# Normalised input projection, gated convolutions, state-space mixing and output projection

A Trainium2 kernel in Tile, and a series of changes to it. Each change is traced through the code, then its result is given.

`phase_project` forms the input projection by seven products over quadrants (`PRODS`), with each operand split into a high and a low `F32R` part and two passes over the token columns. For each work item but the last TensorE accumulates into PSUM tiles of tags `bank0` to `bank3`, `evac` moves the sums into SBUF rows, and deferred functions in `bg` and `later` run convolutions, gates and stores to DRAM tiles. `row(i, ...)` first calls `flush(i)`, so deferred work with that tag is issued before the row gets a new tile. `last_pair` computes the last work item with four plain products while the output weights are loaded and split, and `phase_mix` does the chunked state-space part and the output projection. The kernel has no hand-written semaphores: Tile orders tile accesses and gives a tile its slot at its first write, once the slot's earlier tile is released.

## The inputs

The reference program's inputs, by name, type and shape:

~~~text
x_prompt: float32 [1, 2048, 1024]
x_sample: float32 [1, 64, 1024]
state_conv_a: float32 [1, 1, 2, 1024]
state_conv_b: float32 [1, 1, 3, 2048]
state_ssm: float32 [1, 1, 16, 64, 128]
c_prompt: float32 [1, 1024]
c_sample: float32 [1, 1024]
w_mod: float32 [1, 1024, 3072]
b_mod: float32 [1, 3072]
norm_in_w: float32 [1, 1024]
w_in: float32 [1, 1024, 7184]
conv_a_w: float32 [1, 3, 1024]
norm_a_w: float32 [1, 1024]
conv_b_w: float32 [1, 4, 2048]
conv_b_b: float32 [1, 2048]
dt_bias: float32 [1, 16]
a_log: float32 [1, 16]
d_skip: float32 [1, 16]
norm_b_w: float32 [1, 1024]
w_out: float32 [1, 2048, 1024]
norm_f_w: float32 [1024]
~~~

## The kernel

This version passes the check below. Parts that the changes do not touch are left out, as marked.

~~~python
from collections import deque
from contextlib import ExitStack
import concourse.bass as bass
import concourse.tile as tile
from concourse import mybir
from concourse._compat import with_exitstack
F32 = mybir.dt.float32
F32R = mybir.dt.float32r
AF = mybir.ActivationFunctionType
ALU = mybir.AluOpType
D = 1024
NP_TOK = 2048
NS_TOK = 64
NTOK = NP_TOK + NS_TOK
KT = D // 128
NCH = 17
NH = 16
EPS = 1e-5
PASS = ((0, 512, ((0, 512),)), (1024, 544, ((0, 272), (272, 272))))
PRODS = ("A11", "S1", "S2", "S4", "S3", "A12", "A22")
COL_B, COL_C, COL_H, COL_G, COL_Z, COL_X, COL_DT = 0, 1024, 2048, 3072, 4096, 5120, 7168
@with_exitstack
# ... lines 23 to 29 left out
):
    nc = tc.nc
    PE, ACT, DVE, POOL, SP = nc.tensor, nc.scalar, nc.vector, nc.gpsimd, nc.sync
# ... lines 33 to 35 left out
    def tile_rows(ap):
        return ap.rearrange("k (t p) -> (k t) p", p=128)
    def pool(stack, name, bufs=1, **kw):
        return stack.enter_context(tc.tile_pool(name=name, bufs=bufs, **kw))
    dram = pool(ctx, "dram", space=bass.MemoryType.DRAM)
    xb_d = dram.tile([NCH, 128, 2, 8, 128], F32, tag="xb_d", name="xb_d")
    z_d = dram.tile([NCH, 128, 8, 128], F32, tag="z_d", name="z_d")
    va_d = dram.tile([NCH, 128, 8, 128], F32, tag="va_d", name="va_d")
    r_d = dram.tile([NCH * NH, 128], F32, tag="r_d", name="r_d")
    g_d = dram.tile([2, D], F32, tag="g_d", name="g_d")
    vb_d = dram.tile([128, 8, NS_TOK], F32, tag="vb_d", name="vb_d")
    s0_d = dram.tile([128, D], F32, tag="s0_d", name="s0_d")
    hs_d = dram.tile([128, KT, 1088], F32, tag="hs_d", name="hs_d")
    const = pool(ctx, "const")
    cst = const.tile([128, 256], F32, tag="cst", name="cst")
    ident, umask = cst[:, 0:128], cst[:, 128:256]
    ones = const.tile([128, 128], F32, tag="ones", name="ones")
    par = const.tile([128, 128], F32, tag="par", name="par")
    ini = const.tile([128, 80], F32, tag="ini", name="ini")
    stash = const.tile([128, 128], F32, tag="stash", name="stash")
    scol = const.tile([128, KT, 2], F32, tag="scol", name="scol")
    bcol = const.tile([128, KT, 2], F32, tag="bcol", name="bcol")
    cvec = const.tile([128, 2, KT], F32, tag="cvec", name="cvec")
    dcol = const.tile([128, 8], F32, tag="dcol", name="dcol")
    dt_t = const.tile([128, NCH, NH], F32, tag="dt_t", name="dt_t")
    acum = const.tile([128, NCH, NH], F32, tag="acum", name="acum")
    dend = const.tile([128, NCH, NH], F32, tag="dend", name="dend")
    cdec = const.tile([128, NCH, NH], F32, tag="cdec", name="cdec")
    rbs = const.tile([128, 1], F32, tag="rbs", name="rbs")
    mhalf = const.tile([128, 1], F32, tag="mhalf", name="mhalf")
    stats = pool(ctx, "stats", bufs=4)
    def ca_w(k, t):
        return par[:, k * 8 + t:k * 8 + t + 1]
    def na_w(t):
        return par[:, 24 + t:25 + t]
    def cb_w(k, t):
        return par[:, 32 + k * 16 + t:33 + k * 16 + t]
    def cb_b(t):
        return par[:, 96 + t:97 + t]
    def nb_w(t):
        return par[:, 112 + t:113 + t]
    def rsqrt_mean(ss, n, out):
        ms = stats.tile([128, 1], F32, tag="ms", name="ms")
        DVE.tensor_scalar(out=ms[:n], in0=ss, scalar1=1.0 / D, scalar2=EPS, op0=ALU.mult, op1=ALU.add)
        POOL.tensor_tensor(out=out, in0=ms[:n], in1=mhalf[:n], op=ALU.pow)
    wo = {}
    def phase_project():
# ... lines 83 to 86 left out
        def bank(no=None):
            if no is None:
                no = ring.pop(0)
                ring.append(no)
            return psum.tile([128, 512], F32, tag=f"bank{no}", name=f"bank{no}")
        for no in range(8):
            bank(no)
        lp = pool(stack, "lp", bufs=1, reuse_waits="tile")
        hs1 = pool(hstack, "hs1", bufs=1, side="right", reuse_waits="tile")
        raws = [hs1.tile([128, KT, 256], F32, tag=f"raw{i}", name=f"raw{i}") for i in range(2)]
        carry_b = lp.tile([128, 16, 3], F32, tag="carry_b", name="carry_b")
        carry_a = lp.tile([128, 8, 2], F32, tag="carry_a", name="carry_a")
        wdt = lp.tile([128, 12, 48], F32R, tag="wdt", name="wdt")
        bg, later, now = deque(), deque(), [0]
        def push(cost, fn, tags=(), ready=0):
            bg.append((ready, cost, frozenset(tags), fn))
        def after(fn, tags=(), wait=1):
            later.append((now[0] + wait, frozenset(tags), fn))
# ... lines 105 to 111 left out
        def run_bg(credit):
            while bg and credit > 0 and bg[0][0] <= now[0]:
                item = bg.popleft()
                item[3]()
                credit -= item[1]
            return credit
        def flush(tag=None):
            def mine(tags):
                return tag is None or tag in tags
            while True:
                hit = [x for x in later if mine(x[1])]
                if hit:
                    later.remove(hit[0])
                    hit[0][2]()
                elif any(mine(x[2]) for x in bg):
                    bg.popleft()[3]()
                else:
                    return
        def row(i, shape, name):
            flush(i)
            return (hs1 if 2 <= i <= 5 else lp).tile(shape, F32, tag=f"row{i}", name=name)
        for i in (0, 1, 6, 7, 2, 3, 4, 5):
            row(i, [128, 1094], f"row{i}_")
        hq = {}
        def h_tile(q, half):
            p = hs1 if q in ("A11", "A12", "A22") else hs2[0]
            hq[q] = [p.tile([128, 4, half], F32R, tag=f"{kind}{q}", name=f"{kind}{q}") for kind in ("hi", "lo")]
            return hq[q]
        def split(src, hi, lo):
            ACT.copy(out=hi, in_=src)
            DVE.tensor_tensor(out=lo, in0=src, in1=hi.bitcast(F32), op=ALU.subtract)
        hs2 = []
        for q in ("A11", "A12", "A22"):
            h_tile(q, 544)
        def load_rows(chunks, rows):
            out = []
            for i, (c, r) in enumerate(zip(chunks, rows)):
                t = row(r, [128, D], "xt")
                n = 128 if c < 16 else 64
                SP.dma_start(out=t[:n], in_=x_prompt[c * 128:c * 128 + 128, :] if c < 16 else x_sample)
                out.append((i * 128, n, t))
            return out
        def x_sums(xs, ss, i0=0, i1=4):
            for i, (off, n, t) in list(enumerate(xs))[i0:i1]:
                for h in range(2):
                    junk = lp.tile([128, 544], F32, tag="junk", name="junk")
                    ACT.activation(out=junk[:n, 0:512], in_=t[:n, h * 512:(h + 1) * 512], func=AF.Square,
                                   accum_out=ss[:n, i, h:h + 1])
        def x_ss():
            return stats.tile([128, 4, 2], F32, tag="ss", name="ss", bufs=2)
        def x_scale(xs, ss):
            w, n = len(xs), xs[0][1]
            ms = stats.tile([128, 4], F32, tag="ms4", name="ms4", bufs=2)
            DVE.tensor_tensor(out=ms[:n, 0:w], in0=ss[:n, 0:w, 0], in1=ss[:n, 0:w, 1], op=ALU.add)
            DVE.tensor_scalar(out=ms[:n, 0:w], in0=ms[:n, 0:w], scalar1=1.0 / D, scalar2=EPS, op0=ALU.mult, op1=ALU.add)
            POOL.tensor_tensor(out=ms[:n, 0:w], in0=ms[:n, 0:w], in1=mhalf[:n].to_broadcast([n, w]), op=ALU.pow)
            for i, (off, m, t) in enumerate(xs):
                DVE.tensor_scalar(out=t[:m], in0=t[:m], scalar1=ms[:m, i:i + 1], scalar2=None, op0=ALU.mult)
        def turn_x(xs, k):
            pt = bank()
            for off, n, t in xs:
                PE.transpose(pt[:, off:off + n], t[:n, k * 128:(k + 1) * 128], ident[:n, :n])
            return pt
        SRC = ((0, 0), (0, 1), (0, 0), (1, 1), None, (1, 0), (1, 0))
        wstate = {}
        def w_load(g):
            if g >= len(work):
                return
            raw = raws[g % 2] = hs1.tile([128, KT, 256], F32, tag=f"raw{g % 2}", name="raw")
            col = work[g][0]
            SP.dma_start(out=raw, in_=w_in[:, col:col + 256].rearrange("(k p) f -> p k f", p=128))
            wstate[g] = {"raw": raw, "w": {}}
        def quarter(raw, i, j):
            return raw[:, 4 * i:4 * i + 4, 128 * j:128 * j + 128]
        def sub(out, a, b):
            DVE.tensor_tensor(out=out, in0=a, in1=b, op=ALU.subtract)
        def w_src(g, j):
            st = wstate[g]
            return st["t3"] if SRC[j] is None else quarter(st["raw"], *SRC[j])
        def w_hi(g, j):
            w = lp.tile([128, 2, 4, 128], F32R, tag=f"w{j}", name=f"w{j}")
            wstate[g]["w"][j] = w
            ACT.copy(out=w[:, 0], in_=w_src(g, j))
        def w_lo(g, j):
            w = wstate[g]["w"][j]
            sub(w[:, 1], w_src(g, j), w[:, 0].bitcast(F32))
            st = wstate[g]
            raw = st["raw"]
            b11, b12, b21, b22 = (quarter(raw, *ij) for ij in ((0, 0), (0, 1), (1, 0), (1, 1)))
            if j == 0:
                st["t3"] = lp.tile([128, 4, 128], F32, tag="t3", name="t3")
# ... lines 203 to 208 left out
        W_COST = (2.1, 1.4, 0.7, 0.7, 0.7, 1.4, 0.7)
        def segs(o, n, base, gap):
            if o + n <= 1024:
                return [(base + o, 0, n)]
            m = max(0, 1024 - o)
            return ([(base + o, 0, m)] if m else []) + [(base + gap + o + m, m, n - m)]
        def product(p, g, s):
            q = PRODS[s]
            w = wstate[g]["w"][s]
            hi, lo = hq[q]
            for u, (o, n) in enumerate(PASS[p][2]):
                ps = banks[u][{0: "x", 1: "y", 2: "x", 3: "y", 4: "x", 5: "z", 6: "x"}[s]]
                for k in range(4):
                    for i, (a, h) in enumerate(((0, hi), (0, lo), (1, hi))):
                        PE.matmul(ps[:, 0:n], w[:, a, k, :], h[:, k, o:o + n],
                                  start=(s in (0, 1, 5) and k == 0 and i == 0), stop=(k == 3 and i == 2), skip_group_check=True)
        banks = {}
        def open_banks(p, g, s):
            for u in range(len(PASS[p][2])):
                b = banks.setdefault(u, {})
                if s == 0:
                    b["x"] = bank(g % 2 if p == 0 else u)
                elif s == 1:
                    b["y"] = bank(2 if p == 0 else 2 + u)
                elif s == 5:
                    b["z"] = bank(3 if p == 0 else 2 + u)
        keep = {}
        def evac(p, g, s):
            half = PASS[p][1]
            kind = work[g][1]
            if s < 3:
                keep[s] = lp.tile([128, 544], F32, tag=f"keep{s}", name=f"keep{s}")
            for u, (o, n) in enumerate(PASS[p][2]):
                b = banks[u]
                if s < 3:
                    ACT.copy(out=keep[s][:, o:o + n], in_=b["y" if s == 1 else "x"][:, 0:n])
                    continue
                f, ps, other, o2 = {3: (1, "y", 2, o), 4: (1, "x", 1, half + o), 5: (0, "z", 0, o), 6: (0, "x", None, half + o)}[s]
                r = kind["rows"][f]
                for col, m0, m in segs(o2, n, kind["base"], kind["gap"]):
                    if other is None:
                        ACT.copy(out=r[:, col:col + m], in_=b[ps][:, m0:m0 + m])
                    else:
# ... lines 252 to 258 left out
        def z_pair(t0):
            kind = {"base": 0, "gap": 0}
            def begin(p):
                kind["rows"] = [row(f, [128, 1088], "z_row") for f in range(2)]
            def done(p, f):
                t, n, r = t0 + f, 2 * PASS[p][1], kind["rows"][f]
                def dst(c0, c1, m):
                    return z_d[c0:c1, :, t, 0:m].rearrange("c p t -> p c t")
                def fin():
                    ACT.activation(out=r[:, 0:n], in_=r[:, 0:n], func=AF.Silu)
                    spill(dst, r, p, 0)
                after(fin, (f,))
            kind.update(begin=begin, done=done)
            return COL_Z + t0 * 128, kind
        def x_pair(t0):
            kind = {"base": 3, "gap": 3}
            def begin(p):
                kind["rows"] = []
                for f in range(2):
                    r, t = row(2 + f, [128, 1094], "raw_row"), t0 + f
                    kind["rows"].append(r)
                    if p == 0:
                        POOL.memset(r[:, 0:3], 0.0)
                    else:
                        POOL.tensor_copy(out=r[:, 0:3], in_=carry_b[:, t, :])
                        POOL.tensor_copy(out=r[:, 1027:1030], in_=ini[:, 16:64].rearrange("p (s t) -> p s t", t=16)[:, :, t])
            def done(p, f):
                t, r = t0 + f, kind["rows"][f]
                n = 1091 if p else 1024
                if t < 8:
                    half, slot = t // 4, t % 4
                else:
                    g = (t - 8) % 4
                    half, slot = g // 2, (4 if t < 12 else 6) + g % 2
                def dst(c0, c1, m):
                    return xb_d[c0:c1, :, half, slot, 0:m].rearrange("c p t -> p c t")
                held = {}
                tags = (2 + f, 4 + f)
                def first():
                    held["acc"] = row(4 + f, [128, 1094], "acc")
                    DVE.tensor_scalar(out=held["acc"][:, 0:n], in0=r[:, 0:n], scalar1=cb_w(0, t), scalar2=None, op0=ALU.mult)
                    if p == 0:
                        POOL.tensor_copy(out=carry_b[:, t, :], in_=r[:, 1024:1027])
                    else:
                        st = stash[:, 0:96].rearrange("p (q s t) -> p q s t", q=2, s=3)
                        POOL.tensor_copy(out=st[:, 0, :, t], in_=r[:, 1024:1027])
                        POOL.tensor_copy(out=st[:, 1, :, t], in_=r[:, 1091:1094])
                    for k in (3, 2, 1):
                        bg.appendleft((0, 1.3, frozenset(tags), lambda k=k: tap(k)))
                def tap(k):
                    acc = held["acc"]
                    DVE.scalar_tensor_tensor(out=acc[:, 0:n], in0=r[:, k:k + n], scalar=cb_w(k, t),
                                             in1=acc[:, 0:n], op0=ALU.mult, op1=ALU.add)
                    if k == 3:
                        after(fin, (4 + f,))
                def fin():
                    acc = held["acc"]
                    ACT.activation(out=acc[:, 0:n], in_=acc[:, 0:n], func=AF.Silu, bias=cb_b(t), scale=1.0)
                    spill(dst, acc, p, 3)
                push(0.7, first, (2 + f,))
            kind.update(begin=begin, done=done)
            return COL_X + t0 * 128, kind
        def a_pairs(t0):
            held = {}
            def c_begin(p):
                kc["rows"] = held["c"] = [row(f, [128, 1094], "c_row") for f in range(2)]
# ... lines 325 to 337 left out
                def first():
                    DVE.tensor_tensor(out=u[:, 2:1026], in0=u[:, 2:1026], in1=c[:, 0:1024], op=ALU.mult)
                    if p:
                        DVE.tensor_tensor(out=u[:, 1028:1092], in0=u[:, 1028:1092], in1=c[:, 1026:1090], op=ALU.mult)
# ... lines 342 to 363 left out
            def times(p, f, r):
                c, n = held["c"][f], 1090 if p else 1024
                DVE.tensor_tensor(out=c[:, 0:n], in0=c[:, 0:n], in1=r[:, 0:n], op=ALU.mult)
            def g_done(p, f):
                r, n = kg["rows"][f], 1090 if p else 1024
                def fin():
                    ACT.activation(out=r[:, 0:n], in_=r[:, 0:n], func=AF.Silu)
                    push(1.3, lambda: times(p, f, r), (f, 6 + f), now[0])
                after(fin, (f, 6 + f))
            def dst(f):
                def at(c0, c1, m):
                    return va_d[c0:c1, :, t0 + f, 0:m].rearrange("c p t -> p c t")
                return at
            def b_done(p, f):
                r, c = kb["rows"][f], held["c"][f]
                def fin():
                    times(p, f, r)
                    after(lambda: spill(dst(f), c, p, 2), (f,))
# ... lines 382 to 391 left out
                def store():
                    SP.dma_start(out=dst(f)(8, 16, 128), in_=c[:, 0:1024].rearrange("p (c t) -> p c t", t=128))
# ... lines 394 to 401 left out
        def dt_parts():
            held = {}
            nn = NCH * NH
            def flat(t):
                return t.rearrange("p c h -> p (c h)")
            def load():
                held["raw"] = raw = lp.tile([128, 12, NH], F32, tag="dt_raw", name="dt_raw")
                SP.dma_start(out=raw[:, 0:8, :], in_=w_in[:, COL_DT:COL_DT + NH].rearrange("(k p) f -> p k f", p=128))
                POOL.memset(wdt[:, :, 32:48].bitcast(F32), 0.0)
                held["bias"] = stats.tile([128, NH], F32, tag="dtb", name="dtb", bufs=1)
                held["av"] = stats.tile([128, NH], F32, tag="alog", name="alog", bufs=1)
# ... lines 413 to 454 left out
                def one():
                    DVE.tensor_scalar(out=q, in0=e, scalar1=2.0, scalar2=None, op0=ALU.add)
                    DVE.reciprocal(out=q, in_=q)
# ... lines 458 to 461 left out
                def term(m):
                    DVE.tensor_tensor(out=sr, in0=sr, in1=q, op=ALU.mult)
                    DVE.tensor_scalar(out=sr, in0=sr, scalar1=2.0 / m, scalar2=None, op0=ALU.add)
# ... lines 465 to 495 left out
        gate_held = {}
        def gate_load(k, r):
            raw = row(r, [128, D], "raw_gate")
            SP.dma_start(out=raw, in_=w_mod.rearrange("(p k) n -> p k n", k=KT)[:, k, 2 * D:3 * D])
            gate_held[k] = raw
        def gate_part(k):
            raw = gate_held.pop(k)
            if k == 0:
                gate_held["no"] = ring.pop(0)
                gate_held["ps"] = bank(gate_held["no"])
            ps = gate_held["ps"]
            for j in range(4):
                PE.matmul(ps[32 * j:32 * j + 2, 0:256], cvec[:, :, k], raw[:, j * 256:(j + 1) * 256],
                          start=(k == 0), stop=(k == KT - 1))
            if k == KT - 1:
                gb = row(4, [128, 256], "gb")
                for j in range(4):
                    q, col = slice(32 * j, 32 * j + 2), slice(j * 256, (j + 1) * 256)
                    SP.dma_start(out=gb[q, 0:256], in_=b_mod[:, 2 * D + j * 256:2 * D + (j + 1) * 256]
                                 .partition_broadcast(2).rearrange("p o n -> p (o n)"))
                    DVE.tensor_tensor(out=gb[q, 0:256], in0=ps[q, 0:256], in1=gb[q, 0:256], op=ALU.add)
                    SP.dma_start(out=g_d[:, col], in_=gb[q, 0:256])
                ring.append(gate_held["no"])
        def load_state():
            it = gate_held["state"] = row(4, [128, 8, 128], "ssm_in")
            SP.dma_start(out=it, in_=state_ssm[0, 0].rearrange("(t e) q n -> (e q) t n", e=2))
# ... lines 522 to 530 left out
        def sample_parts():
            c, n, held = 16, NS_TOK, {}
            sq = stats.tile([128, 2, NS_TOK], F32, tag="sqs", name="sqs", bufs=1)
            def load(hf):
# ... lines 535 to 548 left out
                if hf == 0:
                    for e in range(2):
                        SP.dma_start(out=dcol[64 * e:64 * e + 64, :],
                                     in_=d_skip.rearrange("o (j e) -> o e j", e=2)[0, e].partition_broadcast(64))
            def decay(hf):
                rb = held["rb"]
                r2 = rb.rearrange("p (j e) t -> p j e t", e=2)
                for e in range(2):
                    q = slice(64 * e, 64 * e + 64)
                    ACT.activation(out=held["et"][q], in_=r2[q, :, e, :], func=AF.Exp)
                for h in range(8):
                    ACT.activation(out=rb[:n, h, :], in_=rb[:n, h, :], func=AF.Relu, scale=-1.0,
                                   bias=acum[:n, c, 8 * hf + h:8 * hf + h + 1])
                ACT.activation(out=rb[:n], in_=rb[:n], func=AF.Exp, scale=-1.0)
# ... lines 563 to 584 left out
            def ssd2(hf):
                xb, lt, bc, xd, xe, st = (held[k] for k in ("xb", "rb", "bc", "xd", "xe", "st"))
                py, po, ps = held["p"] = bank(), bank(), bank()
                py4, po4 = (t.rearrange("p (s t) -> p s t", t=128) for t in (py, po))
                for j in range(4):
                    for e in range(2):
                        PE.matmul(py4[64 * e:64 * e + 64, j, 0:n], xd[:n, 2 * j + e, :], lt[:n, 2 * j + e, :],
                                  start=True, stop=True)
                for j in range(4):
                    PE.matmul(po4[:, j, 0:n], st[:, j * 128:(j + 1) * 128], xb[:, 6 + j // 2, :], start=True, stop=True)
                for g in range(2):
                    PE.matmul(ps[:, g * 256:(g + 1) * 256], bc[:n, g, :],
                              xe[:n, 4 * g:4 * g + 4, :].rearrange("p h q -> p (h q)"), start=True, stop=True)
            def join(hf):
                xb, et, zt, st = (held[k] for k in ("xb", "et", "zt", "st"))
# ... lines 600 to 614 left out
            def store(hf):
                pt = bank()
                for j in range(4):
                    PE.transpose(pt[:, j * 128:(j + 1) * 128], held["st"][:, j * 128:(j + 1) * 128], ident)
# ... lines 619 to 621 left out
                if hf:
                    pr = bank()
                    for i in range(2):
                        PE.matmul(pr[:n, 0:1], sq[:, i, :], ones[:, 0:1], start=(i == 0), stop=(i == 1))
                    rsqrt_mean(pr[:n, 0:1], n, rbs[:n])
            return load, decay, ssd1, ssd2, join, store
        zs = [z_pair(2 * i) for i in range(4)]
        xs_ = [x_pair(2 * i) for i in range(8)]
        as_ = [a_pairs(2 * i) for i in range(4)]
        mixed = []
        for g in range(2):
            for i in range(4):
                mixed += [xs_[4 * g + i], as_[g][i]]
        tail = as_[2] + as_[3]
        work = [zs[0]] + mixed + tail + zs[1:] + zs + mixed + tail
        NP0 = 28
        hooks = {}
        def hook(g, s, fn):
            hooks.setdefault((g, s), []).append(fn)
        dt_load, dt_split, dt_project, dt_gather, dt_softplus, dt_decays, dt_turn = dt_parts()
        for k in range(8):
            hook(17 + k // 2, 1 + 3 * (k % 2), lambda k=k: gate_load(k, 2 + k % 2))
            hook(17 + k // 2 + (k % 2), 6 if k % 2 == 0 else 2, lambda k=k: gate_part(k))
        hook(16, 3, dt_load)
        hook(17, 0, dt_split)
        hook(18, 3, lambda: dt_project(0, 5))
        hook(18, 5, lambda: dt_gather(0))
        hook(21, 3, load_state)
        hook(22, 1, turn_state)
        xin = {}
        def store_h(t, k0, o, n):
            SP.dma_start(out=hs_d[:, k0:k0 + t.shape[1], o:o + n], in_=t[:, :, 0:n])
        def sample_x():
            xin["s"] = load_rows([16], [2])
            xin["ss"] = x_ss()
            x_sums(xin["s"], xin["ss"])
        def sample_h():
            (off, n, t), = xin["s"]
            pt = bank()
            for k in range(KT):
                PE.transpose(pt[:, k * 64:(k + 1) * 64], t[:n, k * 128:(k + 1) * 128], ident[:n, :n])
            o = row(3, [128, KT, 64], "h_s")
            for k in range(KT):
                ACT.activation(out=o[:, k, :], in_=pt[:, k * 64:(k + 1) * 64], func=AF.Identity,
                               scale=scol[:, k, 1:2], bias=bcol[:, k, 1:2])
            store_h(o, 0, 1024, 64)
        hook(22, 5, sample_x)
        hook(23, 0, lambda: x_scale(xin["s"], xin["ss"]))
        hook(23, 2, sample_h)
        def group_load(gi):
            xin[gi] = load_rows(range(8 + 4 * gi, 12 + 4 * gi), range(2, 6))
            xin[gi, "ss"] = x_ss()
        def group_turn(gi, j):
            o = row(6 + j % 2, [128, 2, 512], "h_g")
            for i in range(2):
                k = 2 * j + i
                pt = turn_x(xin[gi], k)
                ACT.activation(out=o[:, i, :], in_=pt, func=AF.Identity, scale=scol[:, k, 0:1], bias=bcol[:, k, 0:1])
            store_h(o, 2 * j, 512 * gi, 512)
        for gi, (gl, gt) in enumerate(((24 * 7, 25 * 7), (25 * 7 + 4, 26 * 7 + 3))):
            hook(gl // 7, gl % 7, lambda gi=gi: group_load(gi))
            for i in range(2):
                hook((gt - 3 + i) // 7, (gt - 3 + i) % 7, lambda gi=gi, i=i: x_sums(xin[gi], xin[gi, "ss"], 2 * i, 2 * i + 2))
            hook((gt - 1) // 7, (gt - 1) % 7, lambda gi=gi: x_scale(xin[gi], xin[gi, "ss"]))
            for j in range(4):
                hook((gt + j) // 7, (gt + j) % 7, lambda gi=gi, j=j: group_turn(gi, j))
        def temp(r, name, k0, o):
            ts = []
            for i in range(2):
                t = row(r + i, [128, 2, 544], name)
                SP.dma_start(out=t, in_=hs_d[:, k0 + 2 * i:k0 + 2 * i + 2, o:o + 544])
                ts.append(t)
            return ts
        tm = {}
        def second_in():
            tm["a"] = temp(2, "t_a11", 0, 0)
            tm["b"] = temp(4, "t_a21", 0, 544)
            tm["c"] = temp(6, "t_a22", 4, 544)
        def put(q, ts):
            hi, lo = h_tile(q, 544)
            for i in range(2):
                split(ts[i], hi[:, 2 * i:2 * i + 2, :], lo[:, 2 * i:2 * i + 2, :])
        def second(s):
# ... lines 705 to 721 left out
            q = PRODS[s]
            put(q, {"A11": tm["a"], "S1": b, "S2": b, "S4": b, "S3": a, "A12": c, "A22": tm["b"]}[q])
        hook(27, 0, second_in)
        for s in range(7):
            hook((27 * 7 + s + 1) // 7, (s + 1) % 7, lambda s=s: second(s))
        hook(30, 0, lambda: dt_project(1, 2))
        hook(30, 2, lambda: dt_gather(1))
        hook(30, 4, lambda: dt_softplus(3))
        hook(31, 2, lambda: dt_decays(3))
        hook(31, 4, lambda: dt_turn(4))
        sample = sample_parts()
        for hf, at in ((0, 48 * 7), (1, 49 * 7 + 5)):
            for fn, d in zip(sample, (0, 2, 4, 6, 8, 10)):
                hook((at + d) // 7, (at + d) % 7, lambda fn=fn, hf=hf: fn(hf))
        mods = ExitStack()
        mp = pool(mods, "mp", bufs=2, side="right", reuse_waits="tile")
        rows = mp.tile([128, 128], F32, tag="rows", name="rows", bufs=1)
        irow = mp.tile([80, 128], F32, tag="irow", name="irow", bufs=1)
        cpad = mp.tile([128, KT, 32], F32, tag="cpad", name="cpad", bufs=1)
        SP.dma_start(out=cst, in_=consts)
        for s, cv in enumerate((c_prompt, c_sample)):
            SP.dma_start(out=cvec[:, s, :], in_=cv.rearrange("o (p k) -> p (o k)", k=KT))
        def load_piece(g, j):
            t = mp.tile([128, 2, 512], F32, tag="praw", name="praw", bufs=14)
            SP.dma_start(out=t, in_=w_mod.rearrange("(p k) n -> p k n", k=KT)[:, 2 * j:2 * j + 2, g * 512:(g + 1) * 512])
            return t
        def mod_half(half, pieces):
# ... lines 749 to 754 left out
            mrow = mp.tile([128, 256], F32, tag="mrow", name="mrow")
# ... lines 756 to 759 left out
            m = stats.tile([128, 2, 4, 2], F32, tag="mcol", name="mcol", bufs=1)
# ... lines 761 to 796 left out
        stage = {q: hs1.tile([128, 4, 512], F32, tag=tag, name=f"st{q}")
                 for q, tag in (("A11", "hiA12"), ("A12", "hiA22"), ("A21", "loA12"))}
        def st(q, k):
            return stage[q][k // 2][:, k % 2, :] if q in ("A22", "S") else stage[q][:, k, :]
# ... lines 801 to 822 left out
        def modulate(q, k, eng):
            kk = k + (4 if q in ("A12", "A22") else 0)
            t = st(q, k)
            if eng is ACT:
# ... lines 827 to 829 left out
        mod_half(0, pieces)
        hi, lo = h_tile("A11", 512)
        for k in range(4):
            modulate("A11", k, DVE)
            modulate("A21", k, DVE)
        for k in range(4):
            split(st("A11", k), hi[:, k, :], lo[:, k, :])
        mod_half(1, pieces)
        mods.close()
        hs2.append(pool(hstack, "hs2", bufs=1, side="right", reuse_waits="tile"))
        for q in ("S1", "S2", "S4", "S3"):
            h_tile(q, 544)
        ring[:] = [4, 5, 6, 7]
        stage["S"] = [row(4 + i, [128, 2, 512], "stS") for i in range(2)]
        for k in range(4):
            modulate("A22", k, DVE)
            modulate("A12", k, ACT)
        def first_in(s):
            q = PRODS[s]
            hi, lo = h_tile(q, 512)
            for k in range(4):
                S = st("S", k)
                if q == "S1":
                    DVE.tensor_tensor(out=S, in0=st("A21", k), in1=st("A22", k), op=ALU.add)
                elif q == "S2":
                    sub(S, S, st("A11", k))
                elif q == "S4":
                    sub(S, st("A12", k), S)
                elif q == "S3":
                    S = st("A21", k)
                    sub(S, st("A11", k), S)
                else:
                    S = st(q, k)
# ... lines 863 to 865 left out
        def last_w(j):
            raw = wstate[last]["raw"]
            src = quarter(raw, *((0, 0), (0, 1), (1, 0), (1, 1), (1, 0), (1, 1))[j])
            if j >= 4:
                sub(src, src, quarter(raw, 0, j - 4))
            w = wstate[last]["w"][j] = lp.tile([128, 2, 4, 128], F32R, tag=f"w{j}", name=f"w{j}")
            split(src, w[:, 0], w[:, 1])
        def last_pair():
            w, units = wstate[last]["w"], PASS[1][2]
            pss = {(f, h): [bank(2 * (f + 2 * (1 - h)) + u) for u in range(2)] for h in range(2) for f in range(2)}
            for q, h, js in (("A11", 0, (0, 1)), ("A12", 0, (2, 3)), ("S1", 1, (0, 1)), ("A22", 1, (4, 5))):
                hi, lo = hq[q]
                for f, j in enumerate(js):
                    for u, (o, n) in enumerate(units):
                        for k in range(4):
                            for i, (a, x) in enumerate(((0, hi), (0, lo), (1, hi))):
                                PE.matmul(pss[f, h][u][:, 0:n], w[j][:, a, k, :], x[:, k, o:o + n],
                                          start=(q in ("A11", "S1") and k == 0 and i == 0),
                                          stop=(q in ("A12", "A22") and k == 3 and i == 2))
            hstack.close()
            p1 = mix["sp1"] = pool(ctx, "sp1", side="right", reuse_waits="tile")
            state = mix["state"] = p1.tile([128, 2, 512], F32, tag="state", name="state")
            prefetch(0, 0)
            tails = [p1.tile([128, D], F32, tag="lt", name="wo_raw", bufs=2) for _ in range(2)]
            p1.tile([128, 8, 128], F32, tag="xb", name="xb_", bufs=2)
            wop = pool(ctx, "wop", side="right", reuse_waits="tile")
            for k in (0, 7, 8, 9, 10, 13, 14, 15, 11, 12, 1, 2, 3, 4, 5, 6):
                wo[k] = (wop.tile([128, D], F32R, tag=f"woh{k}", name=f"woh{k}"),
                         wop.tile([128, D], F32R, tag=f"wol{k}", name=f"wol{k}"))
            raw_o = {}
            homes = ["w6", "row6", "row7", None, None, "w6", "row6", "row7", "w2", "w3", "w0", "w1"]
            def load_o(k):
                raw_o[k] = lp.tile([128, D], F32, tag=homes[k], name="wo_raw") if homes[k] else tails.pop(0)
                SP.dma_start(out=raw_o[k], in_=w_out[k * 128:(k + 1) * 128, :])
            va = mix["va"] = state[:, 1, :].rearrange("p (s t) -> p s t", t=NS_TOK)
            ends = [as_[3][3][1]["last"](f) for f in range(2)]
            def evac_last(h, sample):
                for f in range(2):
                    for u, (o, n) in enumerate(units):
                        ends[f][0](pss[f, h][u], 544 * h + o, n, sample)
            for k in range(5):
                load_o(k)
            for k in range(12):
                split_wo(k, raw_o.pop(k))
                if k + 5 < 12:
                    load_o(k + 5)
                if k == 4:
                    decay(0, 0)
                    prefetch(0, 1)
                    SP.dma_start(out=va[:, 0:6, :], in_=va_d[16, :, 0:6, 0:NS_TOK])
                if k == 6:
                    evac_last(0, False)
                if k == 8:
                    decay(0, 1)
            evac_last(1, True)
            evac_last(1, False)
            for f in range(2):
                ends[f][1]()
        credit = 0.0
        last = len(work) - 1
        for g in range(last):
            p = int(g >= NP0)
            slot_us = 2.75 if p == 0 else 3.05
            for s in range(7):
# ... lines 930 to 935 left out
                if s == 2:
                    work[g][1]["begin"](p)
                tg, tj = (g, 6) if s == 0 else (g + 1, s - 1)
                if tg < last:
                    w_hi(tg, tj)
                for fn in hooks.get((g, s), ()):
                    fn()
                if g == 0 and s < 4:
                    first_in(s + 3)
                cost = (W_COST[tj] if tg < last else 0.7) + (0.7 if 3 <= s <= 5 else 0.0) + (0.2 if p and s >= 3 else 0.0)
                credit = min(credit + slot_us - cost, slot_us)
                credit = run_bg(credit)
# ... lines 948 to 952 left out
                if s == 4:
                    work[g][1]["done"](p, 1)
                if s == 6:
                    work[g][1]["done"](p, 0)
        flush()
        last_pair()
        stack.close()
    mix = {}
    loads, held, vb_of = {}, {}, {}
    def split_wo(k, raw):
        hi, lo = wo[k]
        nw = na_w(k) if k < 8 else nb_w(k - 8)
        ACT.activation(out=hi, in_=raw, func=AF.Copy, scale=nw)
        DVE.scalar_tensor_tensor(out=lo, in0=raw, scalar=nw, in1=hi.bitcast(F32), op0=ALU.mult, op1=ALU.subtract)
    def ntok(c):
        return 128 if c < 16 else 64
    def prefetch(c, hf):
        p = mix["sp1"]
        xb = p.tile([128, 8, 128], F32, tag="xb", name="xb", bufs=2)
        SP.dma_start(out=xb, in_=xb_d[c, :, hf])
        rb = p.tile([128, 8, 128], F32, tag="rb", name="rb")
        SP.dma_start(out=rb, in_=r_d[c * 16 + hf * 8:c * 16 + hf * 8 + 8, :].partition_broadcast(128))
        loads[c, hf] = [xb, rb]
    def prefetch_z(c, hf):
        zt = mix["sp"].tile([128, 4, 128], F32, tag="zt", name="zt", bufs=2)
        SP.dma_start(out=zt, in_=z_d[c, :, hf * 4:hf * 4 + 4, :])
        loads[c, hf].append(zt)
    def decay(c, hf):
        h0, rb = hf * 8, loads[c, hf][1]
        lt = mix["sp1"].tile([128, 8, 128], F32, tag="lt", name="lt", bufs=2)
        for h in range(8):
            ACT.activation(out=lt[:, h, :], in_=rb[:, h, :], func=AF.Relu, scale=-1.0, bias=acum[:, c, h0 + h:h0 + h + 1])
        ACT.activation(out=lt, in_=lt, func=AF.Exp, scale=-1.0)
        held[c, hf] = lt
    def phase_mix():
# ... lines 988 to 990 left out
        def bank(tag):
            return psum.tile([128, 512], F32, tag=tag, name=tag, bufs=5 if tag == "sd" else 3)
        def prefetch_va(c):
            va = sp.tile([128, 8, 128], F32, tag="va", name="va")
            SP.dma_start(out=va, in_=va_d[c])
            return va
        def prefetch_x(c):
            xr = sp.tile([128, D], F32, tag="xr", name="xr", bufs=2)
            SP.dma_start(out=xr[:ntok(c)], in_=x_prompt[c * 128:c * 128 + 128, :] if c < 16 else x_sample)
            return xr
        def grow(c, hf):
            if not c:
                return None
            et = sp.tile([128, 4, 128], F32, tag="et", name="et")
# ... lines 1005 to 1009 left out
        def ssd1(c, hf):
# ... lines 1011 to 1020 left out
            bc = sp.tile([128, 4, 128], F32, tag="bc", name="bc")
            xd = sp.tile([128, 8, 64], F32, tag="xd", name="xd")
            xe = sp.tile([128, 8, 64], F32, tag="xe", name="xe")
# ... lines 1024 to 1051 left out
        def join1(c, hf):
            xb = loads[c, hf][0]
            et, py4, po4, ps = held[c, hf]
            yt = sp.tile([128, 4, 128], F32, tag="yt", name="yt", bufs=2)
# ... lines 1056 to 1062 left out
        def join2(c, hf):
# ... lines 1064 to 1066 left out
            if hf == 0:
                vb_of[c] = sp.tile([128, 8, 128], F32, tag="vb", name="vb")
# ... lines 1069 to 1076 left out
        def store_state():
            for hf in range(2):
                ot = sp.tile([128, 4, 128], F32, tag="yt", name="ssm_out", bufs=2)
# ... lines 1080 to 1084 left out
        def split_act(v, n, tag):
            hl = sp.tile([128, 2, 8, 128], F32R, tag=tag, name=tag)
            ACT.copy(out=hl[:, 0, :, 0:n], in_=v[:, :, 0:n])
            return hl
        def split_dve(v, n, hl):
            DVE.tensor_tensor(out=hl[:, 1, :, 0:n], in0=v[:, :, 0:n], in1=hl[:, 0, :, 0:n].bitcast(F32), op=ALU.subtract)
        def square(v, n):
            ACT.activation(out=v[:, :, 0:n], in_=v[:, :, 0:n], func=AF.Square)
        def sum_sq(v, n, tag):
            sq = stats.tile([128, 128], F32, tag="sq" + tag, name="sq" + tag, bufs=1)
# ... lines 1095 to 1097 left out
        def inv_rms(sq, n, tag):
            pr = bank("sd")
            PE.matmul(pr[:n, 0:1], sq[:, 0:n], ones[:, 0:1], start=True, stop=True)
            r = stats.tile([128, 1], F32, tag=tag, name=tag, bufs=2)
# ... lines 1102 to 1117 left out
        def out_mm(hl, k0, c, nn):
            return out_lo(hl, k0, c, nn, out_hi(hl, k0, c, nn))
        def take_a(c, ps, r):
            n = ntok(c)
            t = sp.tile([128, 512], F32, tag="t", name="t", bufs=2)
            ACT.activation(out=t[:n], in_=ps[:n], func=AF.Copy, scale=r[:n])
            return t
        def take_b(c, nn, t, ps, r, xr, ss):
            n, s = ntok(c), slice(nn * 512, (nn + 1) * 512)
            DVE.scalar_tensor_tensor(out=t[:n], in0=ps[:n], scalar=r[:n], in1=t[:n], op0=ALU.mult, op1=ALU.add)
# ... lines 1128 to 1130 left out
        def end_rms(c, ss):
            n = ntok(c)
            DVE.tensor_tensor(out=ss[:n, 0:1], in0=ss[:n, 0:1], in1=ss[:n, 1:2], op=ALU.add)
            rf = stats.tile([128, 1], F32, tag="rf", name="rf")
            rsqrt_mean(ss[:n, 0:1], n, rf[:n])
            return rf
        def scale_out(c, xr, rf):
            n = ntok(c)
            DVE.scalar_tensor_tensor(out=xr[:n], in0=xr[:n], scalar=rf[:n], in1=nf[:n], op0=ALU.mult, op1=ALU.mult)
            SP.dma_start(out=y_prompt[c * 128:c * 128 + 128, :] if c < 16 else y_sample, in_=xr[:n])
        state = mix["state"]
        n, va = NS_TOK, mix["va"]
        vb = sp.tile([128, 8, 128], F32, tag="vb", name="vb_s")
# ... lines 1144 to 1147 left out
        for k, tag, bufs in ((12, "xr", 2), (13, "xr", 2), (14, "gate", 1), (15, "nf", 1)):
            raw_o[k] = sp.tile([128, D], F32, tag=tag, name="wo_raw", bufs=bufs)
# ... lines 1150 to 1182 left out
        gate = sp.tile([128, D], F32, tag="gate", name="gate")
        nf = sp.tile([128, D], F32, tag="nf", name="nf")
        SP.dma_start(out=gate, in_=g_d[1].partition_broadcast(128))
        SP.dma_start(out=nf, in_=norm_f_w.partition_broadcast(128))
        ss = stats.tile([128, 2], F32, tag="fs", name="fs", bufs=2)
# ... lines 1188 to 1192 left out
        tail = sp.tile([128, 128], F32, tag="yt", name="tail", bufs=2)
# ... lines 1194 to 1197 left out
        SP.dma_start(out=tile_rows(conv_a_s[0, 0]), in_=tail[112:128, :])
        def ends(c, t, ps, r, xr, ss):
            rf = []
            return (lambda: take_b(c, 1, t, ps, r, xr, ss), lambda: rf.append(end_rms(c, ss)),
                    lambda: scale_out(c, xr, rf[0]))
        pending = ends(16, t1, pb, rbs, xr, ss)
        xr = prefetch_x(0)
        for c in range(16):
# ... lines 1206 to 1257 left out
            ss = stats.tile([128, 2], F32, tag="fs", name="fs", bufs=2)
# ... lines 1259 to 1270 left out
_INS = ["x_prompt", "x_sample", "state_conv_a", "state_conv_b", "state_ssm", "c_prompt", "c_sample",
        "w_mod", "b_mod", "norm_in_w", "w_in", "conv_a_w", "norm_a_w", "conv_b_w", "conv_b_b",
        "dt_bias", "a_log", "d_skip", "norm_b_w", "w_out", "norm_f_w"]
_OUTS = [(1, 2048, 1024), (1, 64, 1024), (1, 1, 2, 1024), (1, 1, 3, 2048), (1, 1, 16, 64, 128),
         (1, 1, 2, 1024), (1, 1, 3, 2048), (1, 1, 16, 64, 128)]
def kernel(**inputs):
# ... lines 1277 to 1284 left out
    for name, a in [(n, _np.ascontiguousarray(inputs[n])) for n in _INS] + [("consts", consts)]:
        arrays[f"in_{name}_dram"] = a
        args.append(nc.dram_tensor(f"in_{name}_dram", a.shape, _mybir.dt.from_np(a.dtype), kind="ExternalInput").ap())
    for i, shape in enumerate(_OUTS):
        args.append(nc.dram_tensor(f"out_{i}_dram", shape, _mybir.dt.float32, kind="ExternalOutput").ap())
# ... lines 1290 to 1294 left out
~~~

## The check

Each version is built for the chip and then run in the instruction-level simulator with its race detector on. The run must end, and the outputs must be finite and agree with the reference within bounds. A version can fail by a data race (a PSUM bank conflict among them), a semaphore race, a deadlock, NaN or inf, wrong values, a read of memory that it has not written, or a refusal by the build. The simulator fills memory that was never written with NaN and refuses most reads of bytes that still belong to an earlier tile. Tile gives a tile its slot at its first write; tiles of one tag take their slots in the order in which the code first writes them, while other ready work may be reordered; a deadlock over slots is found when the kernel is built.

## Change 1, to the kernel above

~~~diff
--- before.py
+++ after.py
@@ -872,8 +872,8 @@
             split(src, w[:, 0], w[:, 1])
         def last_pair():
             w, units = wstate[last]["w"], PASS[1][2]
-            pss = {(f, h): [bank(2 * (f + 2 * (1 - h)) + u) for u in range(2)] for h in range(2) for f in range(2)}
-            for q, h, js in (("A11", 0, (0, 1)), ("A12", 0, (2, 3)), ("S1", 1, (0, 1)), ("A22", 1, (4, 5))):
+            pss = {(f, h): [bank(2 * (f + 2 * h) + u) for u in range(2)] for h in range(2) for f in range(2)}
+            for q, h, js in (("S1", 1, (0, 1)), ("A22", 1, (4, 5)), ("A12", 0, (2, 3)), ("A11", 0, (0, 1))):
                 hi, lo = hq[q]
                 for f, j in enumerate(js):
                     for u, (o, n) in enumerate(units):
~~~

In `last_pair` the change issues the four products in the order `S1`, `A22`, `A12`, `A11` and swaps which four banks serve each half. Two things are to be checked: whether every bank in `pss` is opened by `start` on the first product issued into it and only there, and whether each bank tile's first write comes after the last read of the tile that held that bank before.

`bank(2 * (f + 2 * h) + u)` gives `h` = 1 banks 4 to 7 and `h` = 0 banks 0 to 3. `S1` is issued first and stands in `start=(q in ("A11", "S1") and k == 0 and i == 0)`, so it opens banks 4 to 7; `A22` continues and stops them. `A12` is the first product into banks 0 to 3 and is not in that tuple, while `A11`, issued after it, is. Banks 0 to 3 are opened by their second product.

Eight one-bank tags fill PSUM, so each has one slot, and a `pss` tile takes it only after the earlier tile's readers. That orders the reuse. But the first write to `pss[0, 0][0]`, bank 0, is `A12`'s matmul without `start`. The Trainium skill's PSUM page says it adds wherever `has_written` is set. The second pass's `"x"` tile set those bits in bank 0 over the same 272 columns, so the matmul reads the earlier tile's bytes.

This comes before the other fault: `A11`'s `start` then clears the bits and overwrites `A12`'s product, which harms a chip too.

Verdict: it reads memory that it has not written, or goes out of bounds.

Result: the version read memory that it had not written, or went out of bounds.

~~~text
RuntimeError: Attempt to read data for psum tensor bank0_11430 (id: 312) accessed memory that's potentially conflicting with
  - bank0_11199 (line 91, id: 306)
~~~

## Change 2, to the kernel above

~~~diff
--- before.py
+++ after.py
@@ -93,7 +93,6 @@
             bank(no)
         lp = pool(stack, "lp", bufs=1, reuse_waits="tile")
         hs1 = pool(hstack, "hs1", bufs=1, side="right", reuse_waits="tile")
-        raws = [hs1.tile([128, KT, 256], F32, tag=f"raw{i}", name=f"raw{i}") for i in range(2)]
         carry_b = lp.tile([128, 16, 3], F32, tag="carry_b", name="carry_b")
         carry_a = lp.tile([128, 8, 2], F32, tag="carry_a", name="carry_a")
         wdt = lp.tile([128, 12, 48], F32R, tag="wdt", name="wdt")
@@ -130,8 +129,6 @@
         def row(i, shape, name):
             flush(i)
             return (hs1 if 2 <= i <= 5 else lp).tile(shape, F32, tag=f"row{i}", name=name)
-        for i in (0, 1, 6, 7, 2, 3, 4, 5):
-            row(i, [128, 1094], f"row{i}_")
         hq = {}
         def h_tile(q, half):
             p = hs1 if q in ("A11", "A12", "A22") else hs2[0]
@@ -141,8 +138,11 @@
             ACT.copy(out=hi, in_=src)
             DVE.tensor_tensor(out=lo, in0=src, in1=hi.bitcast(F32), op=ALU.subtract)
         hs2 = []
-        for q in ("A11", "A12", "A22"):
+        for q in ("A22", "A12", "A11"):
             h_tile(q, 544)
+        for i in (0, 1, 6, 7, 2, 3, 4, 5):
+            row(i, [128, 1094], f"row{i}_")
+        raws = [hs1.tile([128, KT, 256], F32, tag=f"raw{i}", name=f"raw{i}") for i in range(2)]
         def load_rows(chunks, rows):
             out = []
             for i, (c, r) in enumerate(zip(chunks, rows)):
@@ -872,16 +872,16 @@
             split(src, w[:, 0], w[:, 1])
         def last_pair():
             w, units = wstate[last]["w"], PASS[1][2]
-            pss = {(f, h): [bank(2 * (f + 2 * (1 - h)) + u) for u in range(2)] for h in range(2) for f in range(2)}
-            for q, h, js in (("A11", 0, (0, 1)), ("A12", 0, (2, 3)), ("S1", 1, (0, 1)), ("A22", 1, (4, 5))):
+            pss = {(f, h): [bank(2 * (f + 2 * h) + u) for u in range(2)] for h in range(2) for f in range(2)}
+            for q, h, js in (("S1", 1, (0, 1)), ("A22", 1, (4, 5)), ("A12", 0, (2, 3)), ("A11", 0, (0, 1))):
                 hi, lo = hq[q]
                 for f, j in enumerate(js):
                     for u, (o, n) in enumerate(units):
                         for k in range(4):
                             for i, (a, x) in enumerate(((0, hi), (0, lo), (1, hi))):
                                 PE.matmul(pss[f, h][u][:, 0:n], w[j][:, a, k, :], x[:, k, o:o + n],
-                                          start=(q in ("A11", "S1") and k == 0 and i == 0),
-                                          stop=(q in ("A12", "A22") and k == 3 and i == 2))
+                                          start=(q in ("A12", "S1") and k == 0 and i == 0),
+                                          stop=(q in ("A11", "A22") and k == 3 and i == 2))
             hstack.close()
             p1 = mix["sp1"] = pool(ctx, "sp1", side="right", reuse_waits="tile")
             state = mix["state"] = p1.tile([128, 2, 512], F32, tag="state", name="state")
@@ -889,11 +889,11 @@
             tails = [p1.tile([128, D], F32, tag="lt", name="wo_raw", bufs=2) for _ in range(2)]
             p1.tile([128, 8, 128], F32, tag="xb", name="xb_", bufs=2)
             wop = pool(ctx, "wop", side="right", reuse_waits="tile")
-            for k in (0, 7, 8, 9, 10, 13, 14, 15, 11, 12, 1, 2, 3, 4, 5, 6):
+            for k in (7, 8, 0, 1, 2, 3, 4, 5, 9, 10, 11, 12, 13, 14, 15, 6):
                 wo[k] = (wop.tile([128, D], F32R, tag=f"woh{k}", name=f"woh{k}"),
                          wop.tile([128, D], F32R, tag=f"wol{k}", name=f"wol{k}"))
             raw_o = {}
-            homes = ["w6", "row6", "row7", None, None, "w6", "row6", "row7", "w2", "w3", "w0", "w1"]
+            homes = ["w6", "row6", "row7", None, None, "w6", "row6", "row7", "w6", "row6", "row7", "w6"]
             def load_o(k):
                 raw_o[k] = lp.tile([128, D], F32, tag=homes[k], name="wo_raw") if homes[k] else tails.pop(0)
                 SP.dma_start(out=raw_o[k], in_=w_out[k * 128:(k + 1) * 128, :])
@@ -907,18 +907,18 @@
                 load_o(k)
             for k in range(12):
                 split_wo(k, raw_o.pop(k))
-                if k + 5 < 12:
-                    load_o(k + 5)
+                if k + 5 < 8 or 5 <= k <= 8:
+                    load_o(k + 5 if k < 3 else k + 3)
                 if k == 4:
                     decay(0, 0)
                     prefetch(0, 1)
                     SP.dma_start(out=va[:, 0:6, :], in_=va_d[16, :, 0:6, 0:NS_TOK])
                 if k == 6:
-                    evac_last(0, False)
+                    decay(0, 1)
                 if k == 8:
-                    decay(0, 1)
-            evac_last(1, True)
-            evac_last(1, False)
+                    evac_last(1, True)
+                    evac_last(1, False)
+            evac_last(0, False)
             for f in range(2):
                 ends[f][1]()
         credit = 0.0
~~~

The change allocates `hs1`'s tiles in another order and reorders `last_pair`'s products, flags, banks, `wo` tiles, `w_out` loads and evacuations. Two things are to be checked: whether each `load_o` into `w6`, `row6` or `row7` follows the `split_wo` that reads its previous contents and precedes its own, and whether each `pss` bank gets `start` on its first product and is evacuated after its last.

`homes` gives `w6` to k = 0, 5, 8, 11, `row6` to 1, 6, 9 and `row7` to 2, 7, 10; 3 and 4 take `tails`. Loads 0 to 4 stand before the loop. Inside it `split_wo(k, raw_o.pop(k))` comes first. `k + 5 < 8` then loads 5, 6, 7 after splits 0, 1, 2, and `5 <= k <= 8` loads 8 to 11 after splits 5 to 8. Each load in the loop follows the split of its home's previous contents and stands three or five iterations ahead of its own. The two `lt` slots of `tails` are last read by splits 3 and 4, before `decay(0, 0)` at `k == 4` and `decay(0, 1)` at `k == 6` take them.

`S1` then `A22` go to banks 4 to 7, `A12` then `A11` to banks 0 to 3, with 12 matmuls per product and bank. `start` names `A12` and `S1`, `stop` names `A11` and `A22`, so each bank opens on the first of its 24 matmuls and closes on the last. All `evac_last` calls follow the products in the code, and Tile makes each read wait for its bank's matmuls. The new order of `hs1` and `wo` tiles moves addresses: the products, which read the `hs1` and `hs2` tiles, are issued before any tile of `sp1` or `wop` is written, so those tiles' waits run one way.

Verdict: it passes the check.

Result: the version passed the check.

## Change 3, on top of change 2

~~~diff
--- before.py
+++ after.py
@@ -628,20 +628,21 @@
         zs = [z_pair(2 * i) for i in range(4)]
         xs_ = [x_pair(2 * i) for i in range(8)]
         as_ = [a_pairs(2 * i) for i in range(4)]
-        mixed = []
+        mixed = [[], []]
         for g in range(2):
             for i in range(4):
-                mixed += [xs_[4 * g + i], as_[g][i]]
+                mixed[0] += [as_[g][i], xs_[4 * g + i]]
+                mixed[1] += [xs_[4 * g + i], as_[g][i]]
         tail = as_[2] + as_[3]
-        work = [zs[0]] + mixed + tail + zs[1:] + zs + mixed + tail
+        work = [zs[0]] + mixed[0] + tail + zs[1:] + zs + mixed[1] + tail
         NP0 = 28
         hooks = {}
         def hook(g, s, fn):
             hooks.setdefault((g, s), []).append(fn)
         dt_load, dt_split, dt_project, dt_gather, dt_softplus, dt_decays, dt_turn = dt_parts()
         for k in range(8):
-            hook(17 + k // 2, 1 + 3 * (k % 2), lambda k=k: gate_load(k, 2 + k % 2))
-            hook(17 + k // 2 + (k % 2), 6 if k % 2 == 0 else 2, lambda k=k: gate_part(k))
+            hook(18 + k // 2, 1 + 3 * (k % 2), lambda k=k: gate_load(k, 2 + k % 2))
+            hook(18 + k // 2 + (k % 2), 6 if k % 2 == 0 else 2, lambda k=k: gate_part(k))
         hook(16, 3, dt_load)
         hook(17, 0, dt_split)
         hook(18, 3, lambda: dt_project(0, 5))
~~~

The change puts each `as_` pair before its `xs_` pair in the first pass's mixed work and hooks `gate_load` and `gate_part` one work item later. Two things are to be checked: whether every read of `row4` as `ssm_in` by `turn_state` is issued before `gate_part` takes `row4` for `gb`, and whether the last `x_pair`'s taps finish with `row2` and `row3` before `gate_load` refills them.

`load_state` takes `row4` for `ssm_in` at slot (21, 3), and `turn_state` is hooked at (22, 1). `gate_part(7)` now falls at (18 + 3 + 1, 2) = (22, 2), and only with `k == KT - 1` does it call `row(4, [128, 256], "gb")`. The state is turned one slot before `gb` is taken; `row` also flushes deferred work tagged 4, and the first DMA into `gb` waits until `ssm_in` is released. The bank that `gate_part(0)` pops from `ring` goes back in `gate_part(7)`, so a `bank()` call without a number in between cannot take it.

In the first pass `mixed[0]` fills work items 1 to 16, so the last `x_pair` is item 16. Its `done` calls at slots 4 and 6 push `first` with tag `2 + f`, and `first` queues three taps tagged `(2 + f, 4 + f)`. `gate_load(0)` runs at (18, 1) and `gate_load(1)` at (18, 4); each calls `row`, whose `flush(i)` runs `bg` until no item with tag 2 or 3 remains. Every tap that reads `r` is therefore issued before the refill's DMA, which then waits for the slot. Later, `sample_x` takes `row2` at (22, 5), after `gate_part(6)` at (21, 6), and `sample_h` takes `row3` at (23, 2), after `gate_part(7)`.

Verdict: it passes the check.

Result: the version passed the check.

## Change 4, on top of change 2

~~~diff
--- before.py
+++ after.py
@@ -872,8 +872,8 @@
             split(src, w[:, 0], w[:, 1])
         def last_pair():
             w, units = wstate[last]["w"], PASS[1][2]
-            pss = {(f, h): [bank(2 * (f + 2 * h) + u) for u in range(2)] for h in range(2) for f in range(2)}
-            for q, h, js in (("S1", 1, (0, 1)), ("A22", 1, (4, 5)), ("A12", 0, (2, 3)), ("A11", 0, (0, 1))):
+            pss = {(f, h): [bank(2 * (f + 2 * (1 - h)) + u) for u in range(2)] for h in range(2) for f in range(2)}
+            for q, h, js in (("A11", 0, (0, 1)), ("A12", 0, (2, 3)), ("S1", 1, (0, 1)), ("A22", 1, (4, 5))):
                 hi, lo = hq[q]
                 for f, j in enumerate(js):
                     for u, (o, n) in enumerate(units):
~~~

The change returns `last_pair`'s products to the order `A11`, `A12`, `S1`, `A22` and its earlier bank mapping, leaving the flags, tile order and evacuations as they are. Two things are to be checked: whether the `sp1` and `wop` tiles can wait for the `hs1` and `hs2` tiles beneath them without a deadlock, and whether `start` falls on the first product issued into each `pss` bank.

`sp1` and `wop` are opened after `hstack.close()`, and the product loop stands before it. Its matmuls read `hi` and `lo` tiles of `hs1` and `hs2` and `w` tiles of `lp`, and write PSUM; none of them touches a tile of `sp1` or `wop`. Waits therefore run one way, from the new tiles to the matmuls, and close no circle.

`bank(2 * (f + 2 * (1 - h)) + u)` gives `h` = 0 banks 4 to 7 and `h` = 1 banks 0 to 3. The flags remain those of the version it starts from: `start=(q in ("A12", "S1") and k == 0 and i == 0)`. `S1` opens banks 0 to 3 correctly. On banks 4 to 7, though, `A11` is issued first and has no `start`; `A12` follows with it.

The loop's very first matmul goes to `pss[0, 0][0]`, bank 4, which earlier `ring` tiles have used. The Trainium skill's PSUM page says a matmul without `first_mm` accumulates wherever earlier writes left the bit set, so it reads the earlier tile's data. Afterwards `A12`'s `start` would discard the whole `A11` product, so a chip would compute wrong sums too.

Verdict: it reads memory that it has not written, or goes out of bounds.

Result: the version read memory that it had not written, or went out of bounds.

~~~text
RuntimeError: Attempt to read data for psum tensor bank4_11430 (id: 312) accessed memory that's potentially conflicting with
  - bank4_10567 (line 91, id: 291)
~~~
